# A change to a kernel

A Trainium2 kernel in raw Bass. Each change is traced through the code before it is run; then its result is given, and at the end why.

## The inputs

From the reference program:

~~~python
D_MODEL = 1024
BATCH = 1
SEQ = 1024
DEPTH = 1
DEC_BATCH = 8
DEC_SEQ = 1
PAST_LEN = 2048
PAGE_SIZE = 128
NSA_HEADS = 8
NSA_KV_HEADS = 2
NSA_GROUP = NSA_HEADS // NSA_KV_HEADS
HEAD_DIM = 64
ROPE_DIM = HEAD_DIM // 4
ROPE_THETA = 500000.0
CMP_BLOCK = 32
CMP_STRIDE = 16
SEL_BLOCK = 64
SEL_TOPN = 16
WINDOW = 512
Q_BLOCK = 128
FORCE_BONUS = 1000.0
N_NSA_ROWS = 4
DN_HEADS = 4
DN_HEAD_DIM = 128
DN_WIDTH = DN_HEADS * DN_HEAD_DIM
DN_CONV = 4
DN_CHUNK = 64
N_GROUPS = 4
EXPERTS_PER_GROUP = 8
N_EXPERTS = N_GROUPS * EXPERTS_PER_GROUP
TOP_K = 2
D_EXPERT = 512
MOE_BLOCK = 128
EPS = 1e-6
NSA_Q_COLS = NSA_HEADS * HEAD_DIM
NSA_KV_COLS = NSA_KV_HEADS * HEAD_DIM
SPLIT_SIZES = (NSA_Q_COLS,) + (NSA_KV_COLS,) * 6 + (NSA_HEADS * 3, 3 * DN_WIDTH, DN_HEADS, DN_HEADS, DN_WIDTH, D_MODEL, D_MODEL)
IN_COLS = sum(SPLIT_SIZES)
kernel_name = 'hybrid_nsa_gdn_hmoe_step'
~~~

The reference program's inputs, by name, type and shape:

~~~text
x_prompt: float32 [1, 1024, 1024]
x_sample: float32 [8, 1, 1024]
cache_nsa: float32 [1, 160, 128, 4, 2, 64]
page_table: int32 [8, 16]
state_win: float32 [1, 8, 512, 2, 2, 64]
state_dn_conv: float32 [1, 8, 3, 1536]
state_dn_S: float32 [1, 8, 4, 128, 128]
norm_mix: float32 [1, 1024]
w_in: float32 [1, 1024, 5408]
q_norm: float32 [1, 64]
k_norm: float32 [1, 3, 64]
cmp_pos: float32 [1, 2, 32, 64]
w_cmp: float32 [1, 2, 32, 64, 64]
dn_conv_w: float32 [1, 4, 1536]
dn_A_log: float32 [1, 4]
dn_dt_bias: float32 [1, 4]
dn_norm: float32 [1, 128]
w_proj_a: float32 [1, 512, 1024]
w_proj_b: float32 [1, 512, 1024]
w_out: float32 [1, 1024, 1024]
norm_ffn: float32 [1, 1024]
w_router_g: float32 [1, 1024, 4]
b_router_g: float32 [1, 4]
w_router_e: float32 [1, 1024, 32]
b_router_e: float32 [1, 32]
w_gate: float32 [1, 32, 1024, 512]
w_up: float32 [1, 32, 1024, 512]
w_down: float32 [1, 32, 512, 1024]
~~~

## The kernel

This version passes the check below. Parts that the changes do not touch are left out, as marked.

~~~python
from contextlib import ExitStack
import numpy as np
import concourse.bass as bass
from concourse import mybir
BF16 = mybir.dt.bfloat16
F32 = mybir.dt.float32
I32 = mybir.dt.int32
ALU = mybir.AluOpType
ACT = mybir.ActivationFunctionType
AX = mybir.AxisListType
P = 128
D = 1024
KD = D // P
# ... lines 14 to 16 left out
NT = TP // P
# ... lines 18 to 21 left out
NH, NKV, HD = 8, 2, 64
ROT = 8
DH, DD = 4, 128
DW = DH * DD
NE, NG, EPG = 32, 4, 8
# ... lines 27 to 35 left out
FIXED = 3
# ... lines 37 to 58 left out
RAB, RZ, RW = 1304, 1312, 1824
def constants():
    cols, where, at = [], {}, 0
# ... lines 62 to 115 left out
    def at(self, name, offset, shape, dt=F32):
        self.n += 1
        return self.nc.alloc_sbuf_tensor_at(f"{name}_{self.n}", shape, dt, offset=offset)
# ... lines 119 to 132 left out
        self.L, self.start, self.end = L, start, end
# ... lines 134 to 143 left out
A_R = A_OB + DH * TT * 4
A_RS = A_R + NT * RW * 4
A_DN = A_RS + RW * 4
A_OA = A_DN + 12 * TT * 4
# ... lines 148 to 153 left out
A_PIECE = A_R + 128
# ... lines 155 to 157 left out
def keep_awake(nc, C, bank, n):
    for i in range(n):
        nc.tensor.matmul(bank[:, 0:256], C["ident"], C["wide"], start=True, stop=True)
# ... lines 161 to 167 left out
def block_project(nc, L, PS, C, constants_in, table, x_p, x_s, norm_gain, w_in, hT, R, Rs, dnT, state_conv, conv_w, A_log, dt_bias, q_norm, k_norm, state_win, ab_p, ab_s,
# ... lines 169 to 172 left out
    with ctx:
        sem = L.signals.named("p_")
# ... lines 175 to 184 left out
        N = Region(L, A_DN, A_OA)
# ... lines 186 to 190 left out
        F = Region(L, A_FREE, A_END - 512)
# ... lines 192 to 196 left out
        gain = F("q_gain", [P, 3, HD])
# ... lines 198 to 207 left out
        for c, (pieces, at) in enumerate(loads):
# ... lines 209 to 242 left out
        def _(sp):
# ... lines 244 to 269 left out
            sp.dma_start(gain[:, 2, :], k_norm[1].unsqueeze(0).to_broadcast([P, HD])).then_inc(gain_loaded, 16)
# ... lines 271 to 284 left out
        def _(pe):
# ... lines 286 to 288 left out
                    ins = nc.tensor.transpose(PS[4][:, c * NR:(c + 1) * NR], rows[0:NR, c * P:(c + 1) * P], C["ident"][0:NR, 0:NR])
# ... lines 290 to 296 left out
                    ins = nc.tensor.transpose(PS[7][0:3 + TS, x * P:(x + 1) * P], dnT[:, 4 * j + x, TP - 3:TT], C["ident"])
# ... lines 298 to 302 left out
                    ins = nc.tensor.matmul(PS[4][0:n, 8 * t + c:8 * t + c + 1], acc[:, c % 2, t * P:t * P + n], C["ones"][:, 0:1], start=True, stop=True)
# ... lines 304 to 315 left out
                        ins = nc.tensor.transpose(out[:, t * P:(t + 1) * P], rn[:, k:k + 1].to_broadcast([P, P]), C["ident"])
                else:
                    ins = nc.tensor.transpose(out[:, 0:TS], rn[0:TS, 64 + c:65 + c].to_broadcast([TS, P]), C["ident"][0:TS, 0:TS])
                ins.then_inc(bcast_done, 1)
            def turn(t):
                pe.wait_ge(xn_ready, t + 1)
                if t >= 2:
                    pe.wait_ge(ht_done, t - 1)
                n = sizes[t]
                for k in range(KD):
                    ins = nc.tensor.transpose(PS[4 + 2 * (t % 2) + k // 4][:, (k % 4) * P:(k % 4) * P + n],
                                              xn[0:n, t % 2, k * P:(k + 1) * P], C["ident"][0:n, 0:n])
                ins.then_inc(turned, 1)
# ... lines 329 to 423 left out
        def _(pool):
            pool.wait_ge(head_loaded, 16)
            for t, n in enumerate(sizes):
                pool.wait_ge(squares_done, t + 1)
                pool.tensor_scalar(rms[0:n, t:t + 1], rms[0:n, t:t + 1], 1.0 / D, EPS, ALU.mult, ALU.add).then_inc(msq_done, 1)
# ... lines 429 to 456 left out
        def _(dve):
# ... lines 458 to 555 left out
            nc.vector.tensor_scalar(gain[:, 0, :], gain[:, 0, :], HD ** -0.5, None, ALU.mult).then_inc(gain_ready, 1)
# ... lines 557 to 574 left out
def block_delta(nc, L, PS, C, dnT, ab, S_out, s_stored):
    ctx = ExitStack()
    with ctx:
        sem = L.signals.named("g_")
        gsum_done, gcol_ready, rows_tp, grow_done, kk_done, qk_done = map(sem, ("gsum", "gcol", "rows_tp", "grow", "kk", "qk"))
# ... lines 580 to 592 left out
        B, A, low = ([t(f"{n}{i}", C4) for i in range(2)] for n in ("B", "A", "A_low"))
# ... lines 594 to 626 left out
                    ins = nc.tensor.transpose(PS[7][:, hs[h]], gcol[c % 2][:, h:h + 1].to_broadcast([P, P]), C["ident"])
# ... lines 628 to 635 left out
                    nc.tensor.transpose(PS[0][:, hs[h]], dnT[:, 4 + h, tok(c)], C["ident"])
                for h in heads:
                    ins = nc.tensor.transpose(PS[1][:, hs[h]], dnT[:, 8 + h, tok(c)], C["ident"])
# ... lines 639 to 747 left out
        def _(pool):
            def mask(c, l):
                if NL * c + l >= 2:
                    pool.wait_ge(w_done[1], NL * c + l - 1)
                nc.gpsimd.tensor_tensor(B[l % 2][:, :, :], bc64(C[f"level{LV[l]}"]), A[c % 2][:, :, :], ALU.mult).then_inc(mask_done, 1)
            def start(c):
# ... lines 754 to 756 left out
                nc.gpsimd.tensor_tensor(Bf[:, :, :], bc64(C["level1"]), A[c % 2][:, :, :], ALU.mult).then_inc(first_mask, 1)
# ... lines 758 to 782 left out
        def _(dve):
# ... lines 784 to 799 left out
            def coefficients(c):
# ... lines 801 to 806 left out
                nc.vector.tensor_tensor(A[i][dn, :, :], D1[dn, :, 64:P], beta(dn), ALU.mult).then_inc(a_ready, 1)
# ... lines 808 to 923 left out
def block_gate_compress(nc, L, PS, C, state_S, ab_s, S_out, s_stored, dnT, R, Rs, dn_norm, obT, gates_p, gates_s, qT, kT, cmp_pos, w_cmp, cpos, kv_cmp):
    ctx = ExitStack()
    with ctx:
        sem = L.signals.named("h_")
        gain_loaded, silu_done, zg_done, sq_done, ss_done, mean_done, r_done, y_done, y_tp_done, ob_act, ob_dve, dve_step = map(
            sem, ("gain", "silu", "zg", "sq", "ss", "mean", "r", "y", "y_tp", "ob_act", "ob_dve", "dve_step"))
        qk_tp_done, q_copied, k_copied = map(sem, ("qk_tp", "q_copied", "k_copied"))
# ... lines 931 to 937 left out
        T = Region(L, A_FREE, A_OS + 2048)
        sq, gain = T("h_sq", [P, 2, DH, P]), T("h_gain", [P, P])
# ... lines 940 to 947 left out
        tiles = [(dnT[:, 8:12, c * P:(c + 1) * P], R[:, c, RZ:RW].rearrange("p (h n) -> p h n", h=DH)) for c in range(NT)]
# ... lines 949 to 954 left out
        def _(sp):
# ... lines 956 to 963 left out
            sp.dma_start(gain[:, :], dn_norm.unsqueeze(0).to_broadcast([P, P])).then_inc(gain_loaded, 16)
# ... lines 965 to 1001 left out
        def _(pool):
# ... lines 1003 to 1009 left out
            for c, (o, z) in enumerate(tiles):
                pool.wait_ge(silu_done, c + 1)
                nc.gpsimd.tensor_tensor(z, z, gain[:, :].unsqueeze(1).to_broadcast([P, DH, P]), ALU.mult).then_inc(zg_done, 1)
            pool.wait_ge(silu_done, NT + 1)
            nc.gpsimd.tensor_tensor(zs[:, :], zs[:, :], gain[:, :], ALU.mult).then_inc(zg_done, 1)
# ... lines 1015 to 1017 left out
        def _(dve):
# ... lines 1019 to 1030 left out
            nc.vector.tensor_tensor(twin[:, :], C["ident"][:, 0:64], C["ident"][:, 64:P], ALU.add).then_inc(twin_ready, 1)
# ... lines 1032 to 1086 left out
        def _(pe):
            for x in range(2 * DH):
                ins = nc.tensor.transpose(PS[6][:, x * TS:(x + 1) * TS], ab_s[0:TS, 0, x:x + 1].to_broadcast([TS, P]), C["ident"][0:TS, 0:TS])
            ins.then_inc(row_done, 1)
            for c, n, x in cases:
# ... lines 1092 to 1094 left out
                    ins = nc.tensor.transpose(PS[2 * (c % 2)][:, j * P:j * P + n], x[:, j * P:(j + 1) * P], C["ident"][0:n, 0:n])
# ... lines 1096 to 1099 left out
                    ins = nc.tensor.transpose(PS[2 * (c % 2) + 1][:, j * P:j * P + n], x[:, at:at + P], C["ident"][0:n, 0:n])
                ins.then_inc(qk_tp_done, 1)
                if c == 1:
                    pe.wait_ge(pos_loaded, 16)
                    nc.tensor.transpose(PS[7][0:64, 0:64], pos[:, :], C["ident"][0:64, 0:64]).then_inc(pos_tp, 1)
# ... lines 1105 to 1111 left out
                    ins = nc.tensor.matmul(out, bv[:, h, b:b + 1].to_broadcast([P, P]), C["ident"], start=False, stop=True)
# ... lines 1113 to 1141 left out
            def turn(c):
                pe.wait_ge(y_done, c + 1)
                if c >= 4:
                    pe.wait_ge((ob_act, ob_dve)[c % 2], (c - 4) // 2 + 1)
                for h in range(DH):
                    ins = nc.tensor.transpose(turned[c % 4][:, h * P:(h + 1) * P], tiles[c][1][:, h, :], C["ident"])
                ins.then_inc(y_tp_done, 1)
# ... lines 1149 to 1162 left out
            nc.tensor.transpose(PS[3][:, 0:P], zs[:, :], C["ident"]).then_inc(y_tp_done, 1)
# ... lines 1164 to 1169 left out
def block_cmp_norm(nc, L, PS, C, k_gain, n, B, kc, kcT, base, end, bank=0, values=None):
    ctx = ExitStack()
    with ctx:
        sem = L.signals.named(f"r{B}_")
        loaded, mean_done, r_done, k_ready, tp_done, copied, dve_step = map(sem, ("loaded", "mean", "r", "k_ready", "tp", "copied", "dve_step"))
        T = Region(L, base, end)
        gain = T("r_gain", [P, HD])
# ... lines 1177 to 1182 left out
        def _(sp):
            sp.dma_start(gain[:, :], k_gain.unsqueeze(0).to_broadcast([P, HD])).then_inc(loaded, 16)
# ... lines 1185 to 1195 left out
        def _(dve):
# ... lines 1197 to 1213 left out
            for s in range(B):
                dve.wait_ge(tp_done, s + 1)
                nc.vector.tensor_copy(kcT[:, s, 0:n], PS[bank + s % 2][:, 0:n]).then_inc(copied, 1)
        @block.tensor
        def _(pe):
            pe.wait_ge(k_ready, 1)
            for s in range(B):
                if s >= 2:
                    pe.wait_ge(copied, s - 1)
                nc.tensor.transpose(PS[bank + s % 2][:, 0:n], kc[:, s, :], C["ident"][0:n, 0:n]).then_inc(tp_done, 1)
def block_attend_prompt(nc, L, PS, C, qT, kT, kcT, kv_cmp, R, gates, oaT):
# ... lines 1225 to 1227 left out
    with ctx:
        sem = L.signals.named("a_")
        masks_ready, spread_ready, s_done, max_done, exp_done, sc_ready, tp_done, act_pt, dve_pt, pv_done, fin_done, o_done, dve_step, pool_step = map(
            sem, ("masks", "spread", "s", "max", "exp", "sc", "tp", "act_pt", "dve_pt", "pv", "fin", "o", "dve_step", "pool_step"))
        T = Region(L, A_MID - 2 * TT * 4, A_OA)
# ... lines 1233 to 1261 left out
        def at(i, branch, k):
            return (CMP, SEL + k * P, WINB + (k - window(i)) * P)[branch]
# ... lines 1264 to 1287 left out
        def _(pe):
            def score(u, k):
# ... lines 1290 to 1292 left out
                for piece in seg[k]:
# ... lines 1294 to 1296 left out
                    for part in piece:
                        branch, a, k0, tiles, col = part
# ... lines 1299 to 1317 left out
            def turn(f):
                u, k, n, quad = stream[f]
                i, j = units[u]
                if f >= 2:
                    pe.wait_ge(act_pt if on_act[f - 2] else dve_pt, copied[f - 2])
                bank = PS[4 + f % 2]
                if quad is None:
                    pe.wait_ge(spread_ready, u + 1)
                    for b in range(3):
                        ins = nc.tensor.transpose(bank[:, b * P:(b + 1) * P], spread[:, b * P:(b + 1) * P], C["ident"])
                else:
                    pe.wait_ge(exp_done, piece_base[u] + len(pieces(i)[0]) if k == 0 else piece_base[u + 1])
                    for x, (branch, g, at, keys, kt) in enumerate(quad):
                        ins = nc.tensor.transpose(bank[0:keys, x * P:(x + 1) * P], Pb[u % 2][:, g, at:at + keys], C["ident"])
                ins.then_inc(tp_done, 1)
# ... lines 1333 to 1361 left out
        def copy_quad(engine, f):
            u, k, n, quad = stream[f]
            engine.wait_ge(tp_done, f + 1)
# ... lines 1365 to 1380 left out
        def _(dve):
            step = Steps(dve, dve_step)
            def maxima(u, k):
# ... lines 1384 to 1387 left out
                for piece in seg[k]:
                    dve.wait_ge(s_done, n + 1)
                    for part in piece:
                        branch, a, k0, tiles, col = part
# ... lines 1392 to 1436 left out
        def _(pool):
            def widen(u):
                pool.wait_ge(sc_ready, u + 1)
                if u:
                    pool.wait_ge(tp_done, last_of_unit[u - 1] + 1)
# ... lines 1442 to 1454 left out
        def _(act):
            def exps(u, k):
# ... lines 1457 to 1459 left out
                if u >= 2:
                    act.wait_ge(tp_done, last_of_unit[u - 2] + 1)
                    act.wait_ge(sc_ready, u - 1)
                seen = 0
                for piece in seg[k]:
# ... lines 1465 to 1468 left out
                    for part in piece:
                        branch, a, k0, tiles, col = part
# ... lines 1471 to 1491 left out
class Values:
    def __init__(self, nc, L, cache, pages):
        self.cache, self.pages = cache, pages
        self.loaded = [nc.alloc_semaphore(f"value_loaded{i}") for i in range(2)]
# ... lines 1496 to 1507 left out
def block_window_keys(nc, L, PS, C, state_win, page_table, qT, kT, gates_s, qbd, snew, g64, pages, sw, cache, stage, key_loaded):
    ctx = ExitStack()
    with ctx:
        sem = L.signals.named("w_")
        zeroed, qbd_ready, loaded, pages_loaded, other_loaded, tp_done, act_copied, dve_copied, own_done, s_done, new_done = map(
# ... lines 1513 to 1536 left out
        def _(pe):
# ... lines 1538 to 1542 left out
            for b in range(TS):
# ... lines 1544 to 1546 left out
                    ins = nc.tensor.transpose(PS[b % 4][:, t * P:(t + 1) * P], kw[:, b, t, :], C["ident"])
                ins.then_inc(tp_done, 1)
# ... lines 1549 to 1553 left out
        def _(act):
            for b in range(0, TS, 2):
                act.wait_ge(tp_done, b + 1)
                nc.scalar.copy(kwT[:, b, :], PS[b % 4]).then_inc(act_copied, 1)
        @block.vector
        def _(dve):
            for b in range(1, TS, 2):
                dve.wait_ge(tp_done, b + 1)
# ... lines 1562 to 1567 left out
def block_cache_keys(nc, L, PS, C, cache, pages, w_cmp, cpos, qbd, kcs, vcs, stage, key_loaded, values):
    ctx = ExitStack()
    with ctx:
        sem = L.signals.named("k_")
        twin_ready, w_loaded, tp_done, act_copied, dve_copied, half_done, x_act, x_dve, s_done, kv_done, c_copied = map(
# ... lines 1573 to 1577 left out
        Y = Region(L, A_DN + 36864, A_OA - 2080)
# ... lines 1579 to 1583 left out
        def copies(engine, parity, done):
            def copy(b, n):
                half, q = n // 6, n % 6
                engine.wait_ge(tp_done, QS * b + n + 1)
# ... lines 1588 to 1626 left out
        def _(sp):
            for s in range(2, len(steps)):
                if s >= 3:
                    sp.wait_ge(tp_done, 6 * (s - 2))
                load_keys(sp, cache, pages, stage, key_loaded, s)
            sp.wait_ge(tp_done, 6 * 14)
# ... lines 1633 to 1636 left out
        def _(pool):
            values.load(pool, values.pool_loaded, 0, 16)
            values.load(pool, values.pool_loaded, 64, 66)
            pool.wait_ge(tp_done, 6 * 14)
# ... lines 1641 to 1644 left out
        def _(pe):
            def turn(b, n):
                half, q = n // 6, n % 6
                s = 2 * b + half
                if q == 0:
                    pe.wait_ge(key_loaded[s % 3], 16 * HP * (s // 3 + 1))
                m = QS * b + n
                if m >= 2:
                    pe.wait_ge((act_copied, dve_copied)[m % 2], (m - 2) // 2 + 1)
                for k in range(4):
                    ins = nc.tensor.transpose(PS[4 + n % 2][:, k * P:(k + 1) * P], stage[s % 3][:, 4 * (q % 2) + k, q // 2, :], C["ident"])
                ins.then_inc(tp_done, 1)
# ... lines 1657 to 1697 left out
        def _(dve):
            nc.vector.tensor_tensor(twin[:, :], C["ident"][:, 0:64], C["ident"][:, 64:P], ALU.add).then_inc(twin_ready, 1)
# ... lines 1700 to 1704 left out
        at = (MA0, MB0)[n // 4] + 512 * h + P * (n % 4)
# ... lines 1706 to 1708 left out
        at = 512 * h + P * (n % 4)
# ... lines 1710 to 1716 left out
def block_attend_sample(nc, L, PS, C, values, state_win, kcsT, vcs, qbd, snew, g64, sw, Rs, oaT, w_in, wg, g_loaded, w_a, w_b, wp, p_loaded):
    ctx = ExitStack()
    with ctx:
        sem = L.signals.named("b_")
# ... lines 1721 to 1753 left out
        def _(pe):
# ... lines 1755 to 1760 left out
            nc.tensor.transpose(PS[7][0:NCS, 0:64], pcg[:, 0:NCS], C["ident"][0:64, 0:64]).then_inc(ct_done, 1)
# ... lines 1762 to 1767 left out
                    ins = nc.tensor.transpose(PS[4 + h][:, t * 64:(t + 1) * 64], ss[:, k * P:(k + 1) * P], C["ident"][0:64, 0:64])
                ins.then_inc(pt_done, 1)
            for t in range(NW):
                ins = nc.tensor.transpose(PS[0][:, t * 64:(t + 1) * 64], sw[:, t * P:(t + 1) * P], C["ident"][0:64, 0:64])
# ... lines 1772 to 1798 left out
                ins = nc.tensor.transpose(PS[3][:, 8 * b:8 * b + 8], osb[:, b, :], C["ident"][0:NH, 0:NH])
# ... lines 1800 to 1816 left out
        def _(dve):
# ... lines 1818 to 1843 left out
            nc.vector.tensor_scalar(pdd[:, 0, :], C["ident"][0:64, 0:64], ss[:, PAST:PAST + 1], None, ALU.mult).then_inc(pd_ready, 1)
            nc.vector.tensor_scalar(pdd[:, 1, :], C["ident"][0:64, 0:64], sw[:, WIN:WIN + 1], None, ALU.mult).then_inc(pd_ready, 1)
# ... lines 1846 to 1861 left out
def block_merge(nc, L, PS, w_in, w_a, w_b, w_out, hT, oaT, obT, mixed, wg, sg, wp, g_loaded, p_loaded, wo, wo_loaded):
    ctx = ExitStack()
    with ctx:
        sem = L.signals.named("x_")
        mm_done, snapped, sum_done, sig_done, m_done, sg_ready, sp_ready, th_ready, to_ready, pool_step = map(
            sem, ("mm", "snapped", "sum", "sig", "m", "sg_ready", "sp_ready", "th_ready", "to_ready", "pool_step"))
        T = Region(L, A_RS, A_PIECE + 16384 * 7)
# ... lines 1869 to 1872 left out
        to = T("x_to", [P, 3, 2, HALF])
# ... lines 1874 to 1883 left out
        def _(sp):
# ... lines 1885 to 1892 left out
            sp.dma_start(wo[1][:, :, :], w_out[512:D].rearrange("(k p) n -> p k n", p=P)).then_inc(wo_loaded, 16)
# ... lines 1894 to 2011 left out
def block_out(nc, L, PS, C, weights, x_p, x_s, norm_ffn, w_rg, w_re, b_rg, b_re, mixed, wo, wo_loaded, h2_rows, logits, chosen, spare, y_p, y_s):
    ctx = ExitStack()
    with ctx:
        sem = L.signals.named("o_")
        small_loaded, scaled, zeroed, zero_stored, mm_done, x1_done, sq_done, mean_done, r_done, xn_done, h2_done, tp_done, x1T_done, lg_done, lg_copied, summed, part_done, step_sem, exp_in, exp_done = map(
            sem, ("small", "scaled", "zeroed", "zero_stored", "mm", "x1", "sq", "mean", "r", "xn", "h2", "tp", "x1T", "lg", "lg_copied", "summed", "part", "step", "exp_in", "exp"))
        x_loaded = [sem("x_loaded0"), sem("x_loaded1")]
        part_copied = [sem("part_copied0"), sem("part_copied1")]
        h2_stored = [sem("h2_stored0"), sem("h2_stored1")]
        x1_stored = [sem(f"x1_stored{i}") for i in range(3)]
# ... lines 2022 to 2033 stand in the diff
        wr = Z("o_wr", [P, KD, NG + NE])
        gk = Z("o_gk", [P, KD])
        bias = Z("o_bias", [P, NG + NE])
# ... lines 2037 to 2043 stand in the diff
        open_groups, group_scratch = V2("o_open_groups", [P, ROUTED, NG]), V2("o_group_scratch", [P, ROUTED, NG])
        le, others, scratch = (V2("o_" + n, [P, ROUTED, NE]) for n in ("le", "others", "scratch"))
        SAMPLE = 4
        block = ctx.enter_context(nc.Block())
        def store(sp, s):
            t, n = tiles[s]
            sp.wait_ge(h2_done, s + 1)
            sp.dma_start(h2_rows[t * P:t * P + n, :], h2p[0:n, s % 2, :]).then_inc(h2_stored[s % 2], 16)
        @block.sync
        def _(sp):
            for s, (t, n) in enumerate(tiles):
                if s >= 2:
                    sp.wait_ge(x1_done, s - 1)
                src = x_p[0, t * P:(t + 1) * P, :] if t < NT else x_s[:, 0, :]
                sp.dma_start(x[0:n, s % 2, :], src).then_inc(x_loaded[s % 2], 16)
                if s == 0:
                    sp.wait_ge(zeroed, 1)
                    sp.dma_start(h2_rows[TT:TT + 1, :].rearrange("p (h n) -> p h n", h=2), zrow).then_inc(zero_stored, 16)
                    sp.dma_start(gain[:, :], norm_ffn.unsqueeze(0).to_broadcast([P, D])).then_inc(small_loaded, 16)
# ... lines 2063 to 2065 left out
                    sp.dma_start(bias[:, 0:NG], b_rg.unsqueeze(0).to_broadcast([P, NG])).then_inc(small_loaded, 16)
                    sp.dma_start(bias[:, NG:NG + NE], b_re.unsqueeze(0).to_broadcast([P, NE])).then_inc(small_loaded, 16)
                if s >= 1:
                    store(sp, s - 1)
# ... lines 2070 to 2091 stand in the diff
            def project_pieces(s):
                pe.wait_ge(x1_done, s - 1)
                for half in range(2):
                    for i in range(2):
# ... lines 2096 to 2099 left out
            def fold_pieces(s):
                for half in range(2):
                    pe.wait_ge(part_copied[half], 1)
                    ins = nc.tensor.matmul(PS[2 * (s % 2) + half][0:TS, :], C["fold"], parts[:, half, :], start=True, stop=True)
                ins.then_inc(mm_done, 1)
            def router(s):
                n = tiles[s][1]
                pe.wait_ge(x1T_done, s + 1)
                if s == 0:
                    pe.wait_ge(scaled, 1)
                if s >= 2:
                    pe.wait_ge(lg_copied, s - 1)
                for k in range(KD):
                    ins = nc.tensor.matmul(PS[6 + s % 2][0:n, 0:NG + NE], x1T[:, s % 2, k, 0:n], wr[:, k, :], start=(k == 0), stop=(k == KD - 1))
                ins.then_inc(lg_done, 1)
            pe.wait_ge(wo_loaded, 32)
            project(0)
# ... lines 2117 to 2136 stand in the diff
            V = nc.vector
            ids = C["eid"].unsqueeze(1)
            def first_max(x, w, n, onehot, scratch, m):
                b3 = lambda x: x[:, 0:w, :].to_broadcast([P, w, n])
# ... lines 2141 to 2145 left out
            def route(s, w):
                t = tiles[s][0]
                ts, g, e = slice(t, t + w), logits[:, t:t + w, 0:NG], logits[:, t:t + w, NG:NG + NE]
                dve.wait_ge(lg_copied, s + w)
                first_max(g, w, NG, open_groups[:, 0:w, :], group_scratch[:, 0:w, :], gmax)
                V.tensor_tensor(ga[:, ts, :], g, gmax[:, 0:w, :].to_broadcast([P, w, NG]), ALU.subtract).then_inc(exp_in, 1)
                step(V.tensor_scalar(open_groups[:, 0:w, :], open_groups[:, 0:w, :], -1.0, BIG, ALU.add, ALU.mult))
                for i in range(w):
                    ins = V.tensor_tensor(le[:, i, :].rearrange("p (g e) -> p g e", g=NG), e[:, i, :].rearrange("p (g e) -> p g e", g=NG),
                                          open_groups[:, i, :].unsqueeze(2).to_broadcast([P, NG, EPG]), ALU.add)
                step(ins)
                first_max(le[:, 0:w, :], w, NE, oh[0][:, ts, :], scratch[:, 0:w, :], m1)
                step(V.scalar_tensor_tensor(others[:, 0:w, :], oh[0][:, ts, :], -3.0 * BIG, le[:, 0:w, :], ALU.mult, ALU.add))
                first_max(others[:, 0:w, :], w, NE, oh[1][:, ts, :], scratch[:, 0:w, :], m2)
                V.tensor_tensor(ex[:, ts, :], m2[:, 0:w, :], m1[:, 0:w, :], ALU.subtract).then_inc(exp_in, 1)
                step(V.tensor_tensor(A[:, ts, :], oh[0][:, ts, :], oh[1][:, ts, :], ALU.add))
                if t == NT:
                    step(V.tensor_tensor(A[:, NT, :], A[:, NT, :], C["tokvalid"].to_broadcast([P, NE]), ALU.mult))
                for i in range(s, s + w):
                    after = tiles[i + 1][0] if i < NT else NT + 1
                    step(V.tensor_tensor(tally[:, after, :], tally[:, tiles[i][0], :], A[:, tiles[i][0], :], ALU.add))
            step(V.memset(tally[:, 0, :], 0.0))
# ... lines 2168 to 2170 left out
            def copy_logits(s):
                t, n = tiles[s]
                dve.wait_ge(lg_done, s + 1)
                nc.vector.scalar_tensor_tensor(logits[0:n, t, :], PS[6 + s % 2][0:n, 0:NG + NE], r[0:n, t:t + 1], bias[0:n, :], ALU.mult, ALU.add).then_inc(lg_copied, 1)
            dve.wait_ge(small_loaded, 96)
            nc.vector.tensor_tensor(wr[:, :, :], wr[:, :, :], gk[:, :].unsqueeze(2).to_broadcast([P, KD, NG + NE]), ALU.mult).then_inc(scaled, 1)
            for s, (t, n) in enumerate(tiles):
                dve.wait_ge(mm_done, s + 1)
                dve.wait_ge(x_loaded[s % 2], 16 * (s // 2 + 1))
                if s >= 3:
                    dve.wait_ge(sq_done, s - 2)
                    dve.wait_ge(tp_done, s - 2)
                    dve.wait_ge(x1_stored[s % 3], 16 * (s // 3))
                for half in range(2):
                    cols = slice(512 * half, 512 * half + 512)
                    ins = nc.vector.tensor_tensor(x1[0:n, s % 3, cols], PS[2 * (s % 2) + half][0:n, :], x[0:n, s % 2, cols], ALU.add)
                ins.then_inc(x1_done, 1)
                if s + 1 == SAMPLE:
# ... lines 2189 to 2204 stand in the diff
                act.wait_ge(x1_done, s + 1)
                if s >= 1:
                    act.wait_ge(sq_done, s)
                nc.scalar.activation(junk[0:n, :], x1[0:n, s % 3, :], ACT.Square, accum_out=ss[0:n, t:t + 1]).then_inc(sq_done, 1)
                act.dma_start(y_p[t * P:(t + 1) * P, :] if t < NT else y_s, x1[0:n, s % 3, :]).then_inc(x1_stored[s % 3], 16)
                if s + 1 == SAMPLE:
                    act.wait_ge(part_done, 1)
                    act.wait_ge(zero_stored, 16)
                    nc.scalar.copy(parts[:, 0, :], PS[2 * (SAMPLE % 2)][:, :]).then_inc(part_copied[0], 1)
                act.wait_ge(tp_done, s + 1)
                if s >= 2:
                    act.wait_ge(lg_done, s - 1)
                for half in range(2):
                    ins = nc.scalar.copy(x1T[:, s % 2, 4 * half:4 * half + 4, 0:n], PS[4 + half][:, :].rearrange("p (k n) -> p k n", k=4)[:, :, 0:n])
                ins.then_inc(x1T_done, 1)
            act.wait_ge(h2_done, NT + 1)
            act.dma_start(h2_rows[TP - P:TP, :], h2p[:, NT % 2, :]).then_inc(h2_stored[NT % 2], 16)
            act.wait_ge(exp_in, 2 * NT)
            nc.scalar.activation(ga[:, :, :], ga[:, :, :], ACT.Exp).then_inc(exp_done, 1)
            nc.scalar.activation(ex[:, :, :], ex[:, :, :], ACT.Exp).then_inc(exp_done, 1)
            for stored in x1_stored:
                act.wait_ge(stored, 16 * 3)
        @block.gpsimd
        def _(pool):
            pool.wait_ge(small_loaded, 96)
            for s, (t, n) in enumerate(tiles):
                pool.wait_ge(sq_done, s + 1)
# ... lines 2232 to 2242 stand in the diff
    piece = lambda name, i, k: L.at(f"f_{name}", A_PIECE + 16384 * i, [P, k, 4096 // k])
    wg, wu = ([piece(name, i, KD) for i in at] for name, at in (("wg", (4, 6, 0)), ("wu", (1, 2, 7))))
    wd = [piece("wd", i, 4) for i in (5, 3, 8)]
    of = lambda w, e: w[bass.ds(e, 1)]
# ... lines 2247 to 2252 left out
    def load_up(queue, i, e, halves=(0, 1)):
        load_rows(queue, wu, w_up, i, e, u_loaded, halves)
    def load_down(queue, i, e, halves=(0, 1)):
        for h in halves:
            queue.dma_start(wd[i][:, 2 * h:2 * h + 2, :], of(w_down.rearrange("e (k p) n -> e p k n", p=P), e)[:, :, 2 * h:2 * h + 2, :].rearrange("a p k n -> (a p) k n")).then_inc(d_loaded[i][h], 16)
    return wg, wu, wd, g_loaded, u_loaded, d_loaded, load_gate, load_up, load_down
def block_experts(nc, L, PS, C, chosen, chosen_at, spare, weight, weights, h2_rows, tokens, slot_weight, blocks, start, y_p, y_s):
    ctx = ExitStack()
    with ctx:
        sem = L.signals.named("f_")
        wg, wu, wd, g_loaded, u_loaded, d_loaded, load_gate, load_up, load_down = weights
        xt_done, xT_act, xT_dve, gate_half, gate_done, up_half, up_done, silu_done, prod_done, a_done, at_done, aT_done, down_done, out_act, out_dve, gidx_ready, sidx_ready, scattered, held, order = map(
            sem, ("xt", "xT_act", "xT_dve", "gate_half", "gate", "up_half", "up", "silu", "prod", "a", "at", "aT", "down", "out_act", "out_dve", "gidx", "sidx", "scattered", "held", "order"))
        x_loaded, stored = ([sem(n + str(i)) for i in range(2)] for n in ("x_loaded", "stored"))
        NT1 = NT + 1
# ... lines 2268 to 2275 stand in the diff
        sg, a = T("f_sg", [P, 3, P]), T("f_a", [P, 3, P])
        aT = T("f_aT", [P, 3, P])
        val_at = T.start
        out = [T(f"f_out{i}", [P, D]) for i in range(2)]
# ... lines 2280 to 2283 left out
        N = lambda region, name, n: region("t_" + name, [P, NT1, n])
        Z = Region(L, A_OB + 4096, A_R)
        hot_at = Z.start
        hot, eq = Z("t_hot", [P, 2 * NT1, SLOTS]), Z("t_eq", [P, 2 * NT1, MAXBLK])
        fixed_is = L.at("t_fixed_is", hot_at, [P, FIXED, NT1, SLOTS])
        val = L.at("t_val", val_at, [P, 2 * NT1, 2, MAXBLK])
        tmp2 = L.at("t_tmp2", scratch_at, [P, NT1, NE])
        oh, A, tally, ga, ex = (chosen["first"], chosen["second"]), chosen["A"], chosen["tally"], chosen["ga"], chosen["ex"]
        jump, tmp = L.at("t_jump", chosen_at, [P, NE, len(RANK_AT)]), L.at("t_tmp", chosen_at + 4 * NE * (NT1 + 1), [P, NT1, NE])
        H = Region(L, spare, A_OB + 4096)
        count, key, place, brief, most, room, start96 = (H("t_" + n, [P, NE]) for n in ("count", "key", "place", "brief", "most", "room", "start96"))
        blk128 = H("t_blk128", [P, MAXBLK])
        O_ = Region(L, A_PIECE + 9 * 16384, chosen_at)
        far, w1, den = O_("t_far", [P, MAXBLK]), N(O_, "w1", 1), N(O_, "den", 1)
        shift, second, over, end, end2, excl = (T("t_" + n, [P, NE]) for n in ("shift", "second", "over", "end", "end2", "excl"))
        offset, fixed_at, fixed_w1, fixed_w2 = (N(T, n, FIXED) for n in ("offset", "fixed_at", "fixed_w1", "fixed_w2"))
        fixed_val, ebs = T("t_fixed_val", [P, NT1, FIXED, 2]), T("t_ebs", [P, MAXOVER])
        slotf, pos, base = N(Z, "slotf", 2), N(Z, "pos", 2), N(Z, "base", 2)
        iota = Z("t_iota", [P, SLOTS])
        b3 = lambda x, n: x.to_broadcast([P, NT1, n])
        rank = PS[7][:, 0:NT1 * NE].rearrange("p (t e) -> p t e", e=NE)
# ... lines 2305 to 2311 left out
        tiles = lambda b: 2 if short(b) else 3
        block = ctx.enter_context(nc.Block())
        def further(engine, each):
            engine.wait_ge(counted, 2)
# ... lines 2316 to 2355 left out
        def _(pool):
# ... lines 2357 to 2368 left out
            for b in range(2):
                pool.wait_ge(listed, b + 1)
                gather(b)
            for b in range(NSTEP):
                pool.wait_ge(xt_done, b + 1)
                if b + 2 < FIXED:
                    pool.wait_ge(listed, b + 3)
                elif b + 2 == FIXED:
                    pool.wait_ge(all_listed, 2)
# ... lines 2378 to 2396 left out
        def _(pe):
# ... lines 2398 to 2403 left out
                    ins = nc.tensor.transpose(PS[k // 4][:, (k % 4) * SLOTS:(k % 4) * SLOTS + slots_of(b)], x[b % 2][slots(b), k * P:(k + 1) * P], C["ident"][slots(b), slots(b)])
# ... lines 2405 to 2435 left out
            def transposes(b):
                pe.wait_ge(a_done, b + 1)
                for j in range(tiles(b)):
                    ins = nc.tensor.transpose(PS[4][:, j * P:(j + 1) * P], a[:, j, :], C["ident"])
                ins.then_inc(at_done, 1)
            def down(b):
# ... lines 2442 to 2456 left out
                for k in range(4):
# ... lines 2458 to 2461 left out
                    for t in range(2):
                        nc.tensor.matmul(PS[5][row[3], 256 * t:256 * t + 256], part(t, k), wd[w][:, k, 768:D], start=(k == 0 and t == 0), stop=(k == 3 and t == 1))
                for k in range(4):
                    for t in range(3):
                        nc.tensor.matmul(PS[6][row[t], 0:256], part(t, k), wd[w][:, k, 512:768], start=(k == 0), stop=(k == 3))
                    ins = nc.tensor.matmul(PS[6][row[3], 0:256], part(2, k), wd[w][:, k, 768:D], start=(k == 0), stop=(k == 3))
                ins.then_inc(down_done, 1)
# ... lines 2469 to 2474 stand in the diff
            for f in range(FIXED):
                pe.wait_ge(fixed_hot, f + 1)
                for t in range(NT1):
                    n = count_rows(t)
                    ins = nc.tensor.matmul(fixed_bank[f], fixed_is[0:n, f, t, :], fixed_val[0:n, t, f, :], start=(t == 0), stop=(t == NT))
                ins.then_inc(fixed_done, 1)
            def table():
                for i in range(2 * NT1):
                    n = count_rows(i // 2)
                    if i % (2 * NT1 // PARTS) == 0:
                        pe.wait_ge(hot_ready, i // (2 * NT1 // PARTS) + 1)
                    ins = nc.tensor.matmul(PS[7][0:SLOTS, 320:320 + 2 * MAXBLK], hot[0:n, i, :], val[0:n, i, :, :].rearrange("p c b -> p (c b)"), start=(i == 0), stop=(i == 2 * NT1 - 1))
                ins.then_inc(table_done, 1)
            keep_awake(nc, C, PS[6], 14)
# ... lines 2489 to 2509 left out
        def _(act):
# ... lines 2511 to 2513 left out
            def silu(b):
# ... lines 2515 to 2517 left out
                nc.scalar.activation(sg[:, 0:tiles(b), :], PS[2][:, 0:P * tiles(b)].rearrange("p (j n) -> p j n", n=P), ACT.Silu).then_inc(silu_done, 1)
            def copy_out(b, par, count):
# ... lines 2520 to 2527 left out
                nc.scalar.copy(out[par][row[1], 768:D], PS[5][row[3], 256:512]).then_inc(out_act, 1)
            act.wait_ge(iota_done, 1)
            nc.scalar.copy(iota[:, :], PS[2][:, 0:SLOTS]).then_inc(iota_ready, 1)
            act.wait_ge(fixed_weights, FIXED)
            for j in range(3):
                ins = nc.scalar.copy(slot_weight[SLOTS:P, 0:FIXED, j], slot_weight[32 * j:32 * j + 32, 0:FIXED, j])
            ins.then_inc(fixed_spread, 1)
# ... lines 2535 to 2558 left out
        def _(dve):
# ... lines 2560 to 2564 left out
            def weighted(b, weight):
                dve.wait_ge(silu_done, b + 1)
                dve.wait_ge(up_done, b + 1)
                n = tiles(b)
# ... lines 2569 to 2571 left out
            def copy_out(b, par, count):
# ... lines 2573 to 2575 left out
                if short(b):
                    nc.vector.tensor_copy(out[par][slots(b), 512:D], PS[6][SHORT:P, :]).then_inc(out_dve, 1)
                    return
                nc.vector.tensor_copy(out[par][slots(b), 512:768], PS[6][slots(b), 0:256])
                nc.vector.tensor_copy(out[par][row[2], 768:D], PS[6][row[3], 0:256]).then_inc(out_dve, 1)
            def copies(b):
                dve.wait_ge(at_done, b + 1)
                nc.vector.tensor_copy(aT[:, 0:tiles(b), :], PS[4][:, 0:P * tiles(b)].rearrange("p (j n) -> p j n", n=P)).then_inc(aT_done, 1)
# ... lines 2584 to 2587 left out
            step(V.tensor_tensor(weight[:, :, 1], weight[:, :, 0], ex[:, :, 0], ALU.mult))
            step(V.tensor_scalar(offset[:, :, :], A[:, :, 0:FIXED], -4096.0, 4096.0, ALU.mult, ALU.add))
            V.tensor_copy(fixed_val[:, :, :, 0], C["tok"].rearrange("p (t k) -> p t k", k=2)[:, :, 0:1].to_broadcast([P, NT1, FIXED]))
# ... lines 2591 to 2598 stand in the diff
            V.memset(tokens[:, MAXBLK:MAXBLK + 2, 0], TT)
            V.memset(tokens[:, MAXBLK:MAXBLK + 2, 1], TS)
# ... lines 2601 to 2606 stand in the diff
                dve.wait_ge(fixed_done, f + 1)
                V.tensor_scalar(tokens[slot, f:f + 1, 0], fixed_bank[f][:, 0:1], float(TT), None, ALU.add).then_inc(listed, 1)
                step(V.tensor_scalar(far[slot, f:f + 1], fixed_bank[f][:, 0:1], float(-TS), 4096.0, ALU.is_lt, ALU.mult))
                step(V.scalar_tensor_tensor(tokens[slot, f:f + 1, 1], fixed_bank[f][:, 0:1], float(TS), far[slot, f:f + 1], ALU.add, ALU.add))
                V.tensor_copy(slot_weight[slot, f, :], fixed_bank[f][:, 1:2].to_broadcast([SLOTS, 3])).then_inc(fixed_weights, 1)
            fixed_list(0)
            def places():
# ... lines 2614 to 2624 left out
                V.tensor_copy(start[:, 0:FIXED], C["eid"][:, 0:FIXED])
# ... lines 2626 to 2630 left out
            def rooms():
                step(V.tensor_scalar(room[:, :], brief[:, :], float(SHORT - SLOTS), float(SLOTS), ALU.mult, ALU.add))
                step(V.tensor_tensor(room[:, :], room[:, :], most[:, :], ALU.add))
                step(V.memset(room[:, 0:FIXED], float(SLOTS)))
# ... lines 2635 to 2669 left out
            def overflow(cur):
                step(V.tensor_tensor(eb[:, :, :], cur[:, :].unsqueeze(1).to_broadcast([P, MAXOVER, NE]), C["blkid"][:, 0:MAXOVER].unsqueeze(2).to_broadcast([P, MAXOVER, NE]), ALU.is_le))
                step(V.tensor_reduce(ebs[:, :], eb[:, :, :], AX.X, ALU.add))
                V.tensor_scalar(blocks[0:1, NE:NE + MAXOVER], ebs[0:1, :], float(NE - 1), None, ALU.min).then_inc(counted, 1)
                V.tensor_scalar(blocks[0:1, NE + MAXOVER:NE + MAXOVER + 1], cur[0:1, NE - 1:NE], float(NSTEP), None, ALU.add).then_inc(counted, 1)
            def list_others():
                dve.wait_ge(table_done, 1)
                at = PS[7][slot, 320:320 + 2 * MAXBLK]
                V.tensor_scalar(tokens[slot, FIXED:MAXBLK, 0], at[:, FIXED:MAXBLK], float(TT), None, ALU.add).then_inc(all_listed, 1)
                step(V.tensor_scalar(far[slot, FIXED:MAXBLK], at[:, FIXED:MAXBLK], float(-TS), 4096.0, ALU.is_lt, ALU.mult))
                V.scalar_tensor_tensor(tokens[slot, FIXED:MAXBLK, 1], at[:, FIXED:MAXBLK], float(TS), far[slot, FIXED:MAXBLK], ALU.add, ALU.add).then_inc(all_listed, 1)
                V.tensor_copy(slot_weight[slot, FIXED:MAXBLK, :], at[:, MAXBLK + FIXED:2 * MAXBLK].unsqueeze(2).to_broadcast([SLOTS, MAXBLK - FIXED, 3])).then_inc(weights_copied, 1)
# ... lines 2682 to 2689 left out
            dve.wait_ge(fixed_spread, 1)
# ... lines 2691 to 2715 left out
def build(nc, I, O):
    L = Layout(nc)
    whole = nc.alloc_psum_tensor("psum", [P, 4096], F32)
    PS = [whole[:, 512 * i:512 * i + 512] for i in range(8)] + [whole[:, :]]
    table = L.at("constants", A_CONST, [P, CONST.shape[1]])
    C = {name: table[:, a:a + n] for name, (a, n) in WHERE.items()}
    C["wide"] = table[:, 0:256]
    hT = L.at("hT", A_HT, [P, KD, TT])
    R = L.at("R", A_R, [P, NT, RW])
# ... lines 2725 to 2757 left out
    g_loaded, p_loaded = ([nc.alloc_semaphore(f"{n}_loaded{i}") for i in range(2)] for n in ("g", "p"))
# ... lines 2759 to 2797 left out
    ins = {n: nc.dram_tensor(n, a.shape, mybir.dt.from_np(a.dtype), kind="ExternalInput").ap() for n, a in arrays.items()}
# ... lines 2799 to 2802 left out
~~~

## The check

Each version is built for the chip and then run in the instruction-level simulator with its race detector on. The run must end, and the outputs must be finite and agree with the reference within bounds. A version can fail by a data race, a semaphore race, a deadlock, NaN or inf, wrong values, a read of memory that it has not written, or a refusal by the build. The simulator fills memory that was never written with NaN and refuses most reads of bytes that still belong to an earlier tile.

## Change 1, to the kernel above

~~~diff
--- before.py
+++ after.py
@@ -2022,12 +2022,11 @@
         Y = Region(L, A_HT, A_CONST)
         x = Y("o_x", [P, 2, D])
         junk = Y("o_junk", [P, D])
-        h2 = Y("o_h2", [P, 2, D])
+        h2p = Y("o_h2p", [P, 2, D])
         x1T = Y("o_x1T", [P, 2, KD, P])
         gain = Y("o_gain", [P, D])
         load_gate, load_up, load_down = weights[6:]
         x1 = L.at("o_x1", A_OB + 4096, [P, 3, D])
-        h2p = L.at("o_h2p", A_PIECE + 32768, [P, 2, D])
         Z = Region(L, A_RS, A_PIECE + 65536)
         parts = Z("o_parts", [P, 2, 512])
         zrow = parts[0:1, :, :]
@@ -2037,7 +2036,7 @@
         by_row = lambda x: x.rearrange("p (k j r) -> p k r j", k=KD // 2, r=2)
         ss, mean, r = Z("o_ss", [P, 16]), Z("o_mean", [P, 16]), Z("o_r", [P, 16])
         tiles = [(t, P) for t in range(4)] + [(NT, TS)] + [(t, P) for t in range(4, NT)]
-        ROUTED = 2
+        ROUTED = 1
         V2 = Region(L, spare, A_OB + 4096)
         oh, A, tally, ga, ex = (chosen["first"], chosen["second"]), chosen["A"], chosen["tally"], chosen["ga"], chosen["ex"]
         gmax, index, m1, m2 = (V2("o_" + n, [P, ROUTED, 1]) for n in ("gmax", "index", "m1", "m2"))
@@ -2070,22 +2069,32 @@
                 if s in (2, 3, 4, 5):
                     (load_gate, load_up, load_down, load_gate)[s - 2](sp, s // 5, s // 5)
             sp.wait_ge(mm_done, NT + 1)
+            load_up(sp, 1, 1)
             load_gate(sp, 2, 2)
             load_up(sp, 2, 2)
             load_down(sp, 2, 2)
+            sp.wait_ge(lg_copied, NT + 1)
+            sp.wait_ge(zero_stored, 16)
+            load_down(sp, 1, 1)
             sp.wait_ge(h2_stored[0], 16 * 5)
             sp.wait_ge(h2_stored[1], 16 * 4)
-            sp.wait_ge(zero_stored, 16)
-            load_up(sp, 1, 1)
-            sp.wait_ge(lg_copied, NT + 1)
-            load_down(sp, 1, 1)
         @block.tensor
         def _(pe):
+            def turn(s):
+                n = tiles[s][1]
+                pe.wait_ge(x1_done, s + 1)
+                if s >= 1:
+                    pe.wait_ge(x1T_done, s)
+                for k in range(KD):
+                    ins = nc.tensor.transpose(PS[4 + k // 4][:, (k % 4) * P:(k % 4) * P + n], x1[0:n, s % 3, k * P:(k + 1) * P], C["ident"][0:n, 0:n])
+                ins.then_inc(tp_done, 1)
             def project(s):
                 t = tiles[s][0]
                 if s >= 2:
                     pe.wait_ge(x1_done, s - 1)
                 for half in range(2):
+                    if half and s >= 1:
+                        turn(s - 1)
                     for k in range(KD):
                         ins = nc.tensor.matmul(PS[2 * (s % 2) + half][:, :], mixed[k][:, t * P:t * P + P], wo[k // 4][:, k % 4, 512 * half:512 * half + 512], start=(k == 0), stop=(k == KD - 1))
                 ins.then_inc(mm_done, 1)
@@ -2117,20 +2126,17 @@
             for s, (t, n) in enumerate(tiles):
                 if s + 1 == SAMPLE:
                     project_pieces(s + 1)
+                    turn(s)
+                    fold_pieces(s + 1)
                 elif s + 1 < len(tiles):
                     project(s + 1)
-                pe.wait_ge(x1_done, s + 1)
-                if s >= 1:
-                    pe.wait_ge(x1T_done, s)
-                for k in range(KD):
-                    ins = nc.tensor.transpose(PS[4 + k // 4][:, (k % 4) * P:(k % 4) * P + n], x1[0:n, s % 3, k * P:(k + 1) * P], C["ident"][0:n, 0:n])
-                ins.then_inc(tp_done, 1)
-                if s + 1 == SAMPLE:
-                    fold_pieces(s + 1)
-                if s >= 1:
-                    router(s - 1)
+                else:
+                    turn(s)
+                if s < NT:
+                    router(s)
+            keep_awake(nc, C, PS[0], 2)
             router(NT)
-            keep_awake(nc, C, PS[0], 12)
+            keep_awake(nc, C, PS[0], 14)
         @block.vector
         def _(dve):
             step = Steps(dve, step_sem)
@@ -2189,16 +2195,17 @@
                     dve.wait_ge(part_done, 2)
                     dve.wait_ge(zero_stored, 16)
                     nc.vector.tensor_copy(parts[:, 1, :], PS[2 * (SAMPLE % 2) + 1][:, :]).then_inc(part_copied[1], 1)
+                if s >= 1:
+                    copy_logits(s - 1)
                 dve.wait_ge(r_done, s + 1)
                 if s >= 2:
-                    dve.wait_ge(h2_done, s - 1)
-                nc.vector.tensor_scalar(h2[0:n, s % 2, :], x1[0:n, s % 3, :], r[0:n, t:t + 1], None, ALU.mult).then_inc(xn_done, 1)
-                if s >= 2:
-                    copy_logits(s - 2)
-                    route(s - 2, 1)
-            copy_logits(NT - 1)
+                    dve.wait_ge(h2_stored[s % 2], 16 * (s // 2))
+                nc.vector.scalar_tensor_tensor(h2p[0:n, s % 2, :].rearrange("p (k r j) -> p k r j", k=KD // 2, r=2), by_row(x1[0:n, s % 3, :]), r[0:n, t:t + 1], by_row(gain[0:n, :]),
+                                               ALU.mult, ALU.mult).then_inc(h2_done, 1)
+                if s >= 1:
+                    route(s - 1, 1)
             copy_logits(NT)
-            route(NT - 1, 2)
+            route(NT, 1)
         @block.scalar
         def _(act):
             for s, (t, n) in enumerate(tiles):
@@ -2232,11 +2239,6 @@
                 nc.gpsimd.tensor_scalar(mean[0:n, t:t + 1], ss[0:n, t:t + 1], 1.0 / D, EPS, ALU.mult, ALU.add).then_inc(mean_done, 1)
                 pool.wait_ge(mean_done, s + 1)
                 nc.gpsimd.tensor_tensor(r[0:n, t:t + 1], mean[0:n, t:t + 1], C["mhalf"][0:n, 0:1], ALU.pow).then_inc(r_done, 1)
-                pool.wait_ge(xn_done, s + 1)
-                if s >= 2:
-                    pool.wait_ge(h2_stored[s % 2], 16 * (s // 2))
-                nc.gpsimd.tensor_tensor(h2p[0:n, s % 2, :].rearrange("p (k r j) -> p k r j", k=KD // 2, r=2), by_row(h2[0:n, s % 2, :]), by_row(gain[0:n, :]),
-                                        ALU.mult).then_inc(h2_done, 1)
 def expert_weights(L, w_gate, w_up, w_down):
     sem = L.signals.named("f_")
     g_loaded, u_loaded, d_loaded = ([[sem(f"{n}{i}_{h}") for h in range(2)] for i in range(3)] for n in ("g_loaded", "u_loaded", "d_loaded"))
@@ -2268,8 +2270,8 @@
         PARTS = 3
         step_sem, rank_done, iota_done, iota_ready, hot_ready, table_done, weights_copied, weights_spread = map(
             sem, ("step", "rank", "iota", "iota_ready", "hot_ready", "table", "weights_copied", "weights_spread"))
-        fixed_hot, fixed_done, listed, fixed_weights, fixed_spread, all_listed, counted = map(
-            sem, ("fixed_hot", "fixed_done", "listed", "fixed_weights", "fixed_spread", "all_listed", "counted"))
+        fixed_rank, fixed_hot, fixed_done, listed, fixed_weights, fixed_spread, all_listed, counted = map(
+            sem, ("fixed_rank", "fixed_hot", "fixed_done", "listed", "fixed_weights", "fixed_spread", "all_listed", "counted"))
         T = Region(L, A_HT, A_CONST)
         x = [T(f"f_x{i}", [P, D]) for i in range(2)]
         xT = [T(f"f_xT{i}", [P, KD, SLOTS]) for i in range(2)]
@@ -2469,6 +2471,8 @@
             cols = lambda x: x.rearrange("p t e -> p (t e)")
             count_rows = lambda t: P if t < NT else TS
             nc.tensor.matmul(PS[2][:, 0:P], C["ones"], C["strictT"], start=True, stop=True).then_inc(iota_done, 1)
+            nc.tensor.matmul(PS[6][:, 256:256 + FIXED * NT1], C["strictT"], A[:, :, 0:FIXED], start=True, stop=False)
+            nc.tensor.matmul(PS[6][:, 256:256 + FIXED * NT1], C["ones"], tally[:, 0:NT1, 0:FIXED], start=False, stop=True).then_inc(fixed_rank, 1)
             nc.tensor.matmul(PS[7][:, 0:NE * NT1], C["strictT"], cols(A[:, :, :]), start=True, stop=False)
             nc.tensor.matmul(PS[7][:, 0:NE * NT1], C["ones"], cols(tally[:, 0:NT1, :]), start=False, stop=True)
             nc.tensor.matmul(PS[7][:, NE * NT1:NE * NT1 + NE], C["ones"], tally[:, NT1, :], start=True, stop=True).then_inc(rank_done, 1)
@@ -2591,8 +2595,8 @@
             step(V.tensor_tensor(fixed_w1[:, :, :], oh[0][:, :, 0:FIXED], b3(weight[:, :, 0:1], FIXED), ALU.mult))
             step(V.tensor_tensor(fixed_w2[:, :, :], oh[1][:, :, 0:FIXED], b3(weight[:, :, 1:2], FIXED), ALU.mult))
             step(V.tensor_tensor(fixed_val[:, :, :, 1], fixed_w1[:, :, :], fixed_w2[:, :, :], ALU.add))
-            dve.wait_ge(rank_done, 1)
-            step(V.tensor_tensor(fixed_at[:, :, :], rank[:, :, 0:FIXED], offset[:, :, :], ALU.add))
+            dve.wait_ge(fixed_rank, 1)
+            step(V.tensor_tensor(fixed_at[:, :, :], PS[6][:, 256:256 + FIXED * NT1].rearrange("p (t e) -> p t e", e=FIXED), offset[:, :, :], ALU.add))
             dve.wait_ge(iota_ready, 1)
             for f in range(FIXED):
                 V.tensor_tensor(fixed_is[:, f, :, :], iota[:, :].unsqueeze(1).to_broadcast([P, NT1, SLOTS]), fixed_at[:, :, f:f + 1].to_broadcast([P, NT1, SLOTS]), ALU.is_equal).then_inc(fixed_hot, 1)
@@ -2601,6 +2605,7 @@
             step(V.tensor_scalar(second[:, :], C["eid"], -1.0, float(NE), ALU.mult, ALU.add))
             step(V.tensor_scalar(second[:, 0:FIXED], C["eid"][:, 0:FIXED], -1e6, -1e6, ALU.mult, ALU.add))
             V.tensor_scalar(blk128[:, :], C["blkid"], float(SLOTS), None, ALU.mult)
+            dve.wait_ge(rank_done, 1)
             step(V.tensor_copy(count[:, :], PS[7][:, NE * NT1:NE * NT1 + NE]))
             slot = slice(0, SLOTS)
             def fixed_list(f):
~~~

### Trace

**Step 1. The diff in order.**
- 2022: `h2` is dropped from Y. `h2p` [P,2,D] takes its place and leaves A_PIECE+32768.
- 2037: `ROUTED` goes from 2 to 1, so the `V2` scratch tiles shrink.
- 2070, SP: `load_up(1,1)` now follows `mm_done`. `load_down(1,1)` follows `lg_copied` and `zero_stored`. The `h2_stored` waits come last.
- 2070 and 2117, PE: `turn(s)` becomes a function, called inside `project(s+1)` between the halves. `router(s)` runs one trip earlier. `keep_awake` on PS[0] is 2, then 14.
- 2189, DVE: `copy_logits(s-1)`, a fused `scalar_tensor_tensor` into `h2p` with `h2_done`, and `route(s-1, 1)`. The tail is `copy_logits(NT)`, `route(NT, 1)`.
- 2232, Pool: the `h2p` multiply and its waits go.
- 2268, 2469, 2591, 2601: new semaphore `fixed_rank`, two matmuls into PS[6][:,256:283], DVE reads them, and the `rank_done` wait moves before `count`.

**Step 2. Sizes.** NT = 8 and TS = 8. `tiles` has 9 entries: t = 0,1,2,3,8,4,5,6,7 for s = 0..8.

**Step 3. Placement.** `h2p` has the 8192 bytes per partition that `h2` had, so Y does not grow. `load_up(1,1)` writes piece 2 (A_PIECE+32768..49152), which the old `h2p` used. Z spans A_RS = A_R+58368 to A_R+65664, inside piece 3 (A_R+49280..65664). That is wd[1], written by `load_down(1,1)`. Its wait for `lg_copied` 9 covers `r`, `bias` and `wr`, because `copy_logits(8)` follows the last read of `r` on DVE. `zero_stored` covers `zrow`, and `parts` was read before `mm_done` 9. Nothing there is overwritten early.

**Step 4. PE against DVE and ACT: can the new order lock?**
First trips: `project(0)`; `project(1)` half 0 into PS[2]; `turn(0)` waits `x1_done` 1, which needs of PE only `mm_done` 1; half 1; `router(0)` waits `x1T_done` 1. DVE trip 1 needs `mm_done` 2, then `lg_done` 1, both issued.
Trip s=3: `project_pieces(4)`, `turn(3)` (`x1_done` 4, `x1T_done` 3), `fold_pieces(4)` waiting on `part_copied`. DVE trip 3 copies its part before `copy_logits(2)`, whose `router(2)` is already issued. ACT copies its part before it waits for `tp_done` 4. `router(3)` needs `lg_copied` 2, given in DVE trip 2.
Last: `turn(8)` waits `x1_done` 9, so the PS[0] read by x1 has ended before `keep_awake` writes there. `router(8)` needs `lg_copied` 7, from trip 7, so PS[6] is free. The sequence runs through.

**Step 5. x1, PS[4] and PS[5].** `x1[s%3]` is overwritten after `tp_done >= s-2`, so `turn(s-3)` is over. PS[4] and PS[5] are rewritten after `x1T_done >= s`. Both reuses are guarded.

**Step 6. h2p.** DVE waits `h2_stored[s%2] >= 16*(s//2)`. s=2 needs 16 from `store(0)`, issued in SP trip 1. s=4 needs 32 from `store(2)` in SP trip 3. s=8 needs 64 from `store(6)` in SP trip 7. ACT stores tile 8 after `h2_done` 9. Totals are 80 and 64, the numbers SP waits for. `gain` is covered by DVE's `small_loaded` 96. x1 is ordered through `x1_done`, ACT, Pool and `r_done`.

**Step 7. Operand form of the fused instruction.** The shapes are [n,4,2,128] on all three operands, and `by_row` strides (256,1,2) do not merge, so three free dims remain. The Trainium skill on DVE scalar operands names a layout of three 3-D patterns for tensor_tensor with no immediates. It does not give the layout of `scalar_tensor_tensor`. A refusal is possible but not shown, and this remains an open risk.

**Step 8. route and `exp_in`.** Each `route` call increments `exp_in` twice: once on the `ga` subtraction, once on the `ex` subtraction.
Before: `route(s-2, 1)` for s = 2..8 is 7 calls, plus `route(NT-1, 2)`: 8 calls, 16 increments. ACT waits `act.wait_ge(exp_in, 2 * NT)` = 16, exactly the total, so no unseen increment exists in that version.
After: `route(s-1, 1)` for s = 1..8 is 8 calls, routes 0..7, 16 increments. Then `route(8, 1)` brings 17 and 18.
Is the ACT wait changed? It stands between the hunks at 2189 and 2232 and remains `2 * NT` = 16.
So ACT is released when `route(7)` does its `ex` subtraction, with `route(8)` still ahead on DVE.

**Step 9. What ACT then touches.** `nc.scalar.activation(ga[:, :, :], ga[:, :, :], ACT.Exp)` reads and writes all 9 token tiles, and so does the one on `ex`. `route(8)` has t = tiles[8][0] = 7 and writes `ga[:, 7:8, :]` and `ex[:, 7:8, :]`. Does another wait order them? ACT's earlier wait `h2_done` 9 is met in DVE trip 8, before even `route(7)`. The `x1_stored` waits come after the Exp. DVE waits in `route(8)` for `lg_copied` 9 and its own steps only; no printed line waits for `exp_done`. Nothing orders the DVE writes of tile 7 with ACT's read or write of the same bytes. Values could also go wrong: tile 7 would be exponentiated before it holds its logits and then left as raw differences.

**Step 10. The experts block.** PE writes PS[6][:,256:283] (27 columns) from A and tally, `start=True` then accumulate, in one bank. DVE reads after `fixed_rank` 1 and needs one PSUM input; `offset` is in SBUF. The next PE write seen in PS[6] is `keep_awake(nc, C, PS[6], 14)`, after the loop that waits `fixed_hot`, which DVE raises after the stepped `fixed_at`. The bank is not shared at that moment. Whether `fixed_bank` names PS[6] is in left-out lines, though its matmuls follow `fixed_hot` as well. `count` reads PS[7] after `rank_done`. These places raise no fault.

**Step 11. Weighing.** The `exp_in` threshold is short by two on every schedule, and it leaves `ga` and `ex` tile 7 shared between ACT and DVE without order. Stale or wrong values would follow, but the race detector should report the unordered access first. A refusal of the fused operand form is the lesser alternative. The forecast is a data race.

Verdict before the run: it fails with a data race (chance of passing: 4 in 100).

### Result

The version was refused by the build.

~~~text
AssertionError: scalar_tensor_tensor: in0 lowers to [[3072, 128], [256, 4], [1, 2], [2, 128]], which has 3 free dimensions of more than one element; the compiler back end takes at most two besides the partition dimension (contiguous dimensions merge: slice or rearrange the operand so that they do, or issue one scalar_tensor_tensor per outer index) (the compiler back end: "ScalarTensorTensor instruction requires 2D or 3D inputs")
  line 2805, in kernel: build(nc, ins, outs)
  line 2786, in build: block_out(nc, L, PS, C, weights, I["x_prompt"], I["x_sample"], I["norm_ffn"][0], I["w_router_g"][0], I["w_router_e"][0],
  line 2140, in block_out: @block.vector
  line 2203, in _: nc.vector.scalar_tensor_tensor(h2p[0:n, s % 2, :].rearrange("p (k r j) -> p k r j", k=KD // 2, r=2), by_row(x1[0:n, s % 3, :]), r[0:n, t:t + 1], by_row(gain[0:n, :]),
~~~

## Trying a fix

The build refuses the fused `scalar_tensor_tensor` into `h2p`; step 7 left this form as an open risk. `in0` is `by_row(x1[0:n, s % 3, :])`: after the partition pair, `[256, 4]`, `[1, 2]` and `[2, 128]` make three free dimensions, and the limit is two. `gain` under `by_row` has the same form. The hunk at 2189 moved this view into that instruction. With `r` fixed, steps 256 and 2 merge, since 256 = 2 * 128, and `h2p` keeps two dimensions; hence two instructions, against four if split on k. `h2_done` must still rise once per tile. The refusal also hid the fault of steps 8 and 9: nine `route` calls raise `exp_in` to 18, so ACT has to wait for `2 * (NT + 1)`.

~~~diff
--- before.py
+++ after.py
@@ -2201,6 +2201,8 @@
                 if s >= 2:
                     dve.wait_ge(h2_stored[s % 2], 16 * (s // 2))
-                nc.vector.scalar_tensor_tensor(h2p[0:n, s % 2, :].rearrange("p (k r j) -> p k r j", k=KD // 2, r=2), by_row(x1[0:n, s % 3, :]), r[0:n, t:t + 1], by_row(gain[0:n, :]),
-                                               ALU.mult, ALU.mult).then_inc(h2_done, 1)
+                for i in range(2):
+                    ins = nc.vector.scalar_tensor_tensor(h2p[0:n, s % 2, :].rearrange("p (k r j) -> p k r j", k=KD // 2, r=2)[:, :, i, :], by_row(x1[0:n, s % 3, :])[:, :, i, :],
+                                                         r[0:n, t:t + 1], by_row(gain[0:n, :])[:, :, i, :], ALU.mult, ALU.mult)
+                ins.then_inc(h2_done, 1)
                 if s >= 1:
                     route(s - 1, 1)
@@ -2227,5 +2229,5 @@
             act.wait_ge(h2_done, NT + 1)
             act.dma_start(h2_rows[TP - P:TP, :], h2p[:, NT % 2, :]).then_inc(h2_stored[NT % 2], 16)
-            act.wait_ge(exp_in, 2 * NT)
+            act.wait_ge(exp_in, 2 * (NT + 1))
             nc.scalar.activation(ga[:, :, :], ga[:, :, :], ACT.Exp).then_inc(exp_done, 1)
             nc.scalar.activation(ex[:, :, :], ex[:, :, :], ACT.Exp).then_inc(exp_done, 1)
~~~

Each half has at most two free dimensions, and the halves write disjoint parts of `h2p`. The increment on the second keeps `h2_done` at nine. Waiting for 18 places both Exp instructions after `route(8)`, and nothing on DVE waits for them before that, so no lock arises. The remaining risk is code the refusal hid: the new matmuls into `PS[6]`, whose output is flat while `A[:, :, 0:FIXED]` has two free dimensions, and left-out lines. Chance of passing: 77 in 100.

The patched version passed the check.

The check passes with both hunks; the patched version was not run on a chip. The patch removes the refused operand form and keeps the fusion and the early `router`, with two fused instructions per tile instead of one. The `exp_in` hunk was not tested alone. The forecast's "nothing on DVE waits for them" rests partly on left-out lines; the pass only bears it out.

## Why change 1 failed

The deciding rule comes from the message: besides the partition dimension, `scalar_tensor_tensor` takes at most two free dimensions of more than one element after merging. Before the change, such views went through `nc.gpsimd.tensor_tensor`, which the build accepted. The hidden second fault has its own rule: a wait must ask for a count that is reached only once the last write it guards is complete. Before, `route(NT - 1, 2)` handled two tiles with two increments, so 16 was the total.

On a chip. The build refuses this version, so no program exists and nothing reaches a chip.

The trace in hindsight. Step 7 found the place and worked out the right strides, then left it at "A refusal is possible but not shown". It gave the shape [n,4,2,128] for all three operands without saying that the output, unlike the two `by_row` inputs, merges to one run of 1024. Step 3 says that `copy_logits(8)` follows the last read of `r`; it is itself that read, and its own `lg_copied` increment covers it.

Step 11 called the refusal "the lesser alternative" without resolving it, although a build refusal comes before any race.

Steps 8 and 9 found a second fault, and their count holds: the wait of 16 lets the `Exp` over all of `ga` and `ex` start before `route(8)` has written tile 7. No run shows it in the failing version. The patched version waits for `2 * (NT + 1)`, which is 18, and so does not have it.

To carry over. For every `scalar_tensor_tensor`, merge each operand's free dimensions by their steps, leave out those of one element, and check that at most two are left. Views accepted by a `tensor_tensor` do not show that they fit.
